# A change to a kernel

A Trainium2 kernel in raw Bass. Each change is traced through the code before it is run; then its result is given, and at the end why.

## The inputs

From the reference program:

~~~python
D_MODEL = 1024
BATCH = 1
SEQ = 256
DEPTH = 2
HEAD_DIM = 64
MIX_WIDTH = D_MODEL
MOBA_HEADS = 6
MLSTM_HEADS = 4
SWA_Q_HEADS = 6
SWA_KV_HEADS = 2
MOBA_WIDTH = MOBA_HEADS * HEAD_DIM
MLSTM_WIDTH = MLSTM_HEADS * HEAD_DIM
SWA_Q_WIDTH = SWA_Q_HEADS * HEAD_DIM
SWA_KV_WIDTH = SWA_KV_HEADS * HEAD_DIM
MOBA_BLOCK = 256
MOBA_TOPK = 3
MOBA_Q_CHUNK = 64
MLSTM_CHUNK = 64
CONV_WIDTH = 4
SWA_WINDOW = 128
ROPE_THETA = 10000.0
D_FF = 4 * D_MODEL
NORM_EPS = 1e-6
IN_SPLITS = (MOBA_WIDTH, MOBA_WIDTH, MOBA_WIDTH, SWA_Q_WIDTH, SWA_KV_WIDTH, SWA_KV_WIDTH, 2 * MLSTM_WIDTH, MLSTM_WIDTH, MLSTM_WIDTH, MLSTM_HEADS, MLSTM_HEADS)
IN_WIDTH = sum(IN_SPLITS)
GRID_W = 64
NA_HEADS = 8
NA_HEAD_DIM = 64
NA_WIN_ROWS = 8
NA_WIN_COLS = 16
NA_QCOL_BLOCK = NA_WIN_COLS
NA_KCOL_BLOCK = 2 * NA_WIN_COLS
SW_HEADS = 8
SW_KV_HEADS = 2
SW_HEAD_DIM = 64
SW_WINDOW = 128
SW_BLOCK = 128
REL_BUCKETS = 32
REL_MAX_DIST = 128
D_FF_2 = 2816
N_BRANCHES = 2
EPS = 1e-6
NEG = -1e30
def setup_inputs(seed=0):
    out = dict(first_inputs(seed))
    for name, value in second_inputs(seed + 1).items():
        if name != "x":
            out[name + "_2"] = value
    return out
def setup_inputs(seed=0):
    import zlib
    import numpy as np
    out = dict(_drawn_inputs(seed))
    spreads = {}
    factors = {'conv_b': 4.1,
     'igate_b': 8.0,
     'mlstm_norm': 4.509,
     'moba_q_norm': 8.0,
     'moba_k_norm': 8.0,
     'swa_q_norm': 8.0,
     'swa_k_norm': 8.0,
     'swa_sinks': 3.648,
     'ffn1_norm_2': 4.041,
     'mix_norm_2': 4.414,
     'b_gate_2': 8.0,
     'na_q_norm_2': 8.0,
     'na_k_norm_2': 8.0,
     'na_rpb_2': 8.0,
     'sw_q_norm_2': 8.0,
     'sw_k_norm_2': 8.0,
     'sw_sink_2': 8.0,
     't5_rel_table_2': 8.0,
     'ffn2_norm_2': 4.126}
    for name, (base, spread) in spreads.items():
        noise = np.random.default_rng([zlib.crc32(name.encode()), seed]).standard_normal(out[name].shape)
        drawn = base * np.exp(spread * noise) if base else spread * noise
        out[name] = __import__('jax').numpy.asarray(drawn.astype(out[name].dtype))
    for name, factor in factors.items():
        out[name] = (out[name] * factor).astype(out[name].dtype)
    return out
~~~

## The kernel

This version passes the check below. Parts that the changes do not touch are left out, as marked.

~~~python
from contextlib import ExitStack
import numpy as np
import concourse.bass as bass
from concourse import mybir
from concourse.alu_op_type import AluOpType as ALU
F32 = mybir.dt.float32
F32R = mybir.dt.float32r
ACT = mybir.ActivationFunctionType
X = mybir.AxisListType.X
P = 128
S = 256
T = S // P
D = 1024
DC = D // P
DEPTH = 2
HD = 64
EPS = 1e-6
MASK = 1e30
HIGHEST = 3.0e38
FF1 = 4 * D
MOBA, LSTM, SWA, SWA_KV = 6, 4, 6, 2
WINDOW1 = 128
TAPS = 4
# ... lines 24 to 28 left out
ZXQK, ZXI, ZXF, ZMV, ZSV, ZXV, ZXO = (sum(WIDTH1[m] for m in ORDER1[:ORDER1.index(n)])
                                      for n in ("xqk", "xi", "xf", "mv", "sv", "xv", "xo"))
QK1 = 2 * MOBA + SWA + SWA_KV
GRID_W = 64
GRID_H = S // GRID_W
NA, SW, SW_KV = 8, 8, 2
NA_ROWS, NA_COLS = 8, 16
RPB_H, RPB_W = 2 * NA_ROWS - 1, 2 * NA_COLS - 1
WINDOW2 = 128
BUCKETS, MAX_DIST = 32, 128
FF2 = 2816
NAW, SWQW, SWKVW = NA * HD, SW * HD, SW_KV * HD
IN2 = 3 * NAW + SWQW + 2 * SWKVW + 2 * D
ZQA, ZKA, ZVA = 0, NAW, 2 * NAW
ZQS = 3 * NAW
ZKS = ZQS + SWQW
ZVS = ZKS + SWKVW
ZG = ZVS + SWKVW
REL = 2 * S
SWA_ORDER = [h + k * (SWA // SWA_KV) for h in range(SWA // SWA_KV) for k in range(SWA_KV)]
SW_ORDER = [h + k * (SW // SW_KV) for h in range(SW // SW_KV) for k in range(SW_KV)]
HALF = 1024
SLAB = 2 * HALF
RAW, RING = 3, 4
PROBS = 4
TAIL = 3
AHEAD = 3
GROUP = 512
# ... lines 57 to 60 left out
def groups(width):
    return [(c, min(GROUP, width - c)) for c in range(0, width, GROUP)]
def by_columns(name, rows, c0, w):
    chunks = rows // P
    n = HALF // w
    while chunks % n or (chunks // n) % 2 and chunks // n > 1:
        n -= 1
    return [(name, list(range(k, k + n)), c0, w) for k in range(0, chunks, n)]
def by_rows(name, order):
    return [(name, [k], 0, D) for k in order]
IN2_GROUPS = groups(ZG) + [(ZG + c, w) for c, w in groups(2 * D)]
Y_AT = 4
OUT_ORDER = [0, 1, 2, 5, 6, 7, 3, 4]
def plan1():
    plan = []
    for c0, w in groups(IN1):
        plan += by_columns("w_in", D, c0, w)
    plan += by_rows("w_out", OUT_ORDER)
    for c0, w in groups(FF1):
        plan += by_columns("w_up", D, c0, w)
    return plan + by_rows("w_down", range(FF1 // P))
def plan2():
    plan = []
    def ffn(n):
        for c0, w in groups(FF2):
            plan.extend(by_columns(f"ffn{n}_w_gate_2", D, c0, w))
            plan.extend(by_columns(f"ffn{n}_w_up_2", D, c0, w))
        plan.extend(by_rows(f"ffn{n}_w_down_2", range(FF2 // P)))
# ... lines 89 to 102 left out
    def __init__(self):
        self.unit = 0
        self.made = 0
        self.fills = {}
        self.release = {}
        self.turns = 0
        self.marks = {}
    def fill(self, bank, released_by=None):
        n = self.fills[bank] = self.fills.get(bank, 0) + 1
        before = self.release.get(bank)
        self.release[bank] = released_by
        return n, before
    def mark(self, name, n=1):
        self.marks[name] = self.marks.get(name, 0) + n
        return self.marks[name]
def build(nc, a, out):
    ctx = ExitStack()
    with ctx:
        at = [-(-nc.sbuf_base // 64) * 64]
        def sb(name, shape, dt=F32, offset=None):
            size = 4 * int(np.prod(shape[1:]))
            if offset is None:
                offset = at[0]
                at[0] += -(-size // 32) * 32
            return nc.alloc_sbuf_tensor_at(name, shape, dt, offset=offset)
        def sem(name):
            return ctx.enter_context(nc.semaphore(name))
# ... lines 130 to 173 left out
        def over(name, shape):
            t = sb(name, shape, offset=o[0])
            o[0] += 4 * int(np.prod(shape[1:]))
            return t
# ... lines 178 to 217 left out
        acc = [ctx.enter_context(nc.psum_tensor(f"acc{i}", [P, GROUP], F32)) for i in range(4)]
        sc = [ctx.enter_context(nc.psum_tensor(f"sc{i}", [P, GROUP], F32)) for i in range(2)]
        tp = [ctx.enter_context(nc.psum_tensor(f"tp{i}", [P, GROUP], F32)) for i in range(2)]
        const_in = sem("const_in")
        x_in = sem("x_in")
        t5_dram = nc.dram_tensor("t5_by_distance", [SW, REL], F32).ap()
        na_skew = nc.dram_tensor("na_skew", [DEPTH, P, T, NA, S], F32).ap()
# ... lines 225 to 232 left out
        t5_skew = nc.dram_tensor("t5_skew", [P, T, SW, S], F32).ap()
# ... lines 234 to 255 left out
        def wait(eng, what):
            if what is not None:
                eng.wait_ge(what[0], what[1])
        def tick(eng, b, chain, ins):
            ins.then_inc(chain, 1)
            eng.wait_ge(chain, b.mark("chain"))
# ... lines 262 to 339 left out
            def step():
                n = units.pop(0)
                if n == 0:
                    for w in before:
                        wait(pe, w)
                wait(pe, need(n))
                pe.wait_ge(s["unit_lo"], first + n + 1)
                products(b, plan, first + n, hi, lo, [acc[i] for i in banks], n == 0, n == n_units - 1, 0)\
                    .then_inc(s["units_used"], 1)
            return step
        def stream_done(b, banks, n_units):
            b.unit += n_units
            return [(acc_full[i], b.mark(f"acc_full{i}")) for i in banks[:-1]] + [(s["units_used"], b.unit)]
        def turn_fills(b):
            for f in range(DC // 2):
                b.turns += 1
                q = b.mark("tp") - 1
                bank = q % 2
                n, before = b.fill(("tp", bank), (s["turn_lo"], b.turns))
                yield f, bank, n, before, b.turns
        def pe_turn(pe, b, src, need):
            fills = list(turn_fills(b))
            def do(n):
                for f, bank, _, before, k in fills[:n]:
                    wait(pe, need(f))
                    wait(pe, before)
                    for i in range(2):
                        for t in range(T):
                            c = 2 * f + i
                            mm = nc.tensor.transpose(tp[bank][:, i * S + t * P:i * S + (t + 1) * P],
                                                     src(t, c), ident[:, :])
                    mm.then_inc(tp_full[bank], 1)
                del fills[:n]
            return do
        def turned(b, turn, per=2, last=None):
            last = b.turns if last is None else last
            def need(n):
                if n in (3 - per, 4 - per):
                    turn(1)
                return (s["turn_lo"], last - 3 + n * per // 2)
            return need
        def act_turn(act, b, gain):
            fills = list(turn_fills(b))
            def do(n):
                for f, bank, k, _, _ in fills[:n]:
                    act.wait_ge(tp_full[bank], k)
                    for i in range(2):
                        c = 2 * f + i
                        g = 1.0 if gain is None else pcol[:, gain + c:gain + c + 1]
                        ins = nc.scalar.activation(a_hi[:, c, :], tp[bank][:, i * S:(i + 1) * S], ACT.Identity,
                                                   scale=g)
                    ins.then_inc(s["turn_hi"], 1)
                del fills[:n]
# ... lines 393 to 395 left out
            def do(n):
                for f, bank, _, _, k in fills[:n]:
                    dve.wait_ge(s["turn_hi"], k)
                    for i in range(2):
                        c = 2 * f + i
                        g = 1.0 if gain is None else pcol[:, gain + c:gain + c + 1]
                        ins = nc.vector.scalar_tensor_tensor(out=a_lo[:, c, :], in0=tp[bank][:, i * S:(i + 1) * S],
                                                             scalar=g, in1=a_hi[:, c, :].bitcast(F32),
                                                             op0=ALU.mult, op1=ALU.subtract)
                    ins.then_inc(s["turn_lo"], 1)
                del fills[:n]
            return do
        def act_next(b, split, turn, more=0):
            split(b.unit + 1)
            turn(2)
            split(b.unit + more + 2)
            turn(1)
            split(b.unit + more + 3)
            turn(1)
        def dve_next(b, split, add, turn):
            split(b.unit + 1)
            if add is not None:
                add(3)
            turn(1)
            if add is not None:
                add(1)
            turn(1)
            split(b.unit + 2)
            turn(1)
            split(b.unit + 3)
            turn(1)
        def act_norm(act, b, need):
            wait(act, need)
            for t in range(T):
                ins = nc.scalar.activation(work[:, t * D:(t + 1) * D], x[:, t, :], ACT.Square,
                                           accum_out=ss2[:, t:t + 1])
            ins.then_inc(s["ssx_ready"], 1)
            b.mark("norm")
        def dve_norm(dve, b):
            n = b.mark("norm")
            dve.wait_ge(s["ssx_ready"], n)
            nc.vector.tensor_scalar(ms2[:, :], ss2[:, :], 1.0 / D, EPS, ALU.mult, ALU.add).then_inc(s["msx_ready"], 1)
        def zero_halves(kz):
            nc.gpsimd.memset(kz[HD:P, :, 0, :], 0.0)
            nc.gpsimd.memset(kz[0:HD, :, 1, :], 0.0).then_inc(s["kz_ready"], 1)
        def pool_norm(pool, b):
            n = b.mark("norm")
            pool.wait_ge(s["msx_ready"], n)
            nc.gpsimd.tensor_tensor(rstd[:, :], ms2[:, :], half[:, 0:T], ALU.pow).then_inc(s["rstd_ready"], 1)
        def dve_add_x(dve, b, scale, n_units):
            banks = list(enumerate(stream_done(b, range(4), n_units)))
            def do(k):
                for i, full in banks[:k]:
                    wait(dve, full)
                    n, t = i // T, i % T
                    xs = x[:, t, n * GROUP:(n + 1) * GROUP]
                    nc.vector.scalar_tensor_tensor(out=xs, in0=acc[i][:, :], scalar=scale, in1=xs, op0=ALU.mult,
                                                   op1=ALU.add).then_inc(s["x_new"], 1)
                    b.mark("x_new")
                del banks[:k]
            return do
        def released_x(b):
            m = b.marks.get("x_new", 0)
            return [(s["x_new"], m + 1 + i) for i in range(4)]
        def layer_end(eng, name, b):
            eng.sem_inc(layer_done, 1)
            eng.wait_ge(go[name], 1)
            eng.sem_clear(go[name])
        blk = ctx.enter_context(nc.Block())
        BASE = (("pcol1", pcol1), ("ident", ident), ("neg_half", half))
        CONSTS = ((pcol2, "pcol2"), (rope_c, "rope_c"), (rope_s, "rope_s"), (mask_m, "mask_m"), (mask_s, "mask_s"),
                  (pick, "pick"), (mask_n, "mask_n"), (ones, "ones"), (onehot, "onehot"))
        n_const = len(CONSTS) + 2
        STAGES = 4
# ... lines 470 to 515 left out
        def x_need(b, to_come=0):
            k = b.marks.get("x_new", 0) + to_come
            return lambda f: (s["x_new"], k - 2 + 2 * (f // 2))
        def x_chunk(t, c):
            return x[:, t, c * P:(c + 1) * P]
        GCOL_AT = 7
        QK_GROUP = (QK1 * HD - 1) // GROUP
        CONV_AFTER = (ZXF + LSTM - 1) // GROUP + 1
# ... lines 524 to 553 left out
            def turn_heads(n):
                for f, bank, _, before in fills[:n]:
                    wait(pe, before)
                    for i in range(2):
                        for t in range(T):
                            c = (2 * f + i) * P
                            mm = nc.tensor.transpose(tp[bank][:, i * S + t * P:i * S + (t + 1) * P],
                                                     qk[:, t, c:c + P], ident[:, :])
                    mm.then_inc(tp_full[bank], 1)
                del fills[:n]
            def beside(i):
                if i != GCOL_AT:
                    return
                wait(pe, gcol_before)
                pe.wait_ge(s["gate_rows"], 1)
                for t in range(T):
                    for j in range(2):
                        c = (2 * t + j) * LSTM
                        mm = nc.tensor.transpose(acc[gcol_bank][:, c:c + LSTM], g_row[:, j, t * P:(t + 1) * P],
                                                 ident[0:LSTM, 0:LSTM])
                mm.then_inc(acc_full[gcol_bank], 1)
# ... lines 575 to 577 left out
            def chunk_ready(n):
                if n == Y_AT:
                    pe.wait_ge(s["y_ready"], 1)
                    wait(pe, before)
                    for i in range(2):
                        for t in range(T):
                            mm = nc.tensor.transpose(tp[bank][:, i * S + t * P:i * S + (t + 1) * P],
                                                     lstm_h[:, t, i * P:(i + 1) * P], ident[:, :])
                    mm.then_inc(tp_full[bank], 1)
                return (s["pair_lo"], min(n, OUT_ORDER.index(3)) + 1)
# ... lines 588 to 605 left out
        def hidden_fills(b, width):
            for f in range(width // (2 * P)):
                k = b.mark("hid")
                q = b.mark("tp") - 1
                bank = q % 2
                n, before = b.fill(("tp", bank), (s["hid_lo"], k))
                yield f, bank, n, before, k
        def pe_hidden(pe, b, g, width):
            pe.wait_ge(s["act_ready"], b.mark("act_ready"))
            for f, bank, n, before, k in hidden_fills(b, width):
                wait(pe, before)
                for i in range(2):
                    for t in range(T):
                        c = (2 * f + i) * P
                        mm = nc.tensor.transpose(tp[bank][:, i * S + t * P:i * S + (t + 1) * P],
                                                 act_out[g % 2][:, t, c:c + P], ident[:, :])
                mm.then_inc(tp_full[bank], 1)
        def act_hidden(act, b, g, width):
            for f, bank, n, before, k in hidden_fills(b, width):
                act.wait_ge(tp_full[bank], n)
                c = g * (GROUP // P) + 2 * f
                nc.scalar.activation(h_hi[:, c:c + 2, :], tp[bank][:, :].rearrange("p (c s) -> p c s", s=S),
                                     ACT.Copy).then_inc(s["hid_hi"], 1)
        def dve_hidden(dve, b, g, width):
            for f, bank, n, before, k in hidden_fills(b, width):
                dve.wait_ge(s["hid_hi"], k)
                c = g * (GROUP // P) + 2 * f
                nc.vector.tensor_tensor(h_lo[:, c:c + 2, :], tp[bank][:, :].rearrange("p (c s) -> p c s", s=S),
                                        h_hi[:, c:c + 2, :].bitcast(F32), ALU.subtract).then_inc(s["hid_lo"], 1)
        def next_tp(b, released_by):
            q = b.mark("tp") - 1
            bank = q % 2
            n, before = b.fill(("tp", bank), released_by)
            return bank, n, before
        def conv_fill(b):
            return next_tp(b, (s["conv_seen"], b.mark("conv")))
        def gate_fill(b):
            return next_tp(b, (s["gates_seen"], 1))
        def heads_fill(b):
            return next_tp(b, (s["heads_t"], b.mark("heads")))
        def gcol_fill(b):
            _, before = b.fill(("acc", 0), (s["gcol_ready"], 1))
            return 0, b.mark("acc_full0"), before
        def y_fill(b):
            k = b.mark("pair")
            return (*next_tp(b, (s["pair_lo"], k)), k)
        HEADS1 = []
# ... lines 653 to 667 left out
        def head_fills(b, heads):
            soft = [i for i, h in enumerate(heads) if h["kind"] != "lstm"]
            plan = []
            for i, h in enumerate(heads):
# ... lines 672 to 684 left out
                elif i % 2 == 0:
                    pair = b.mark("pair")
                    bank = 2 + (pair - 1) % 2
                    _, before = b.fill(("acc", bank), (s["pair_lo"], pair))
                    e["o"] = (bank, b.mark(f"acc_full{bank}"), before)
                    e["pair"] = pair
                else:
                    e["o"] = plan[-1]["o"]
                    e["pair"] = plan[-1]["pair"]
                plan.append(e)
            return plan
        def pe_heads(pe, b, heads, after_two=None, beside=None):
            fills = head_fills(b, heads)
            hT, kz, probT = (hT1, kz1, probT1) if heads is HEADS1 else (hT2, kz2, probT2)
            z = z1 if heads is HEADS1 else z2
            full = heads is HEADS2
            n = len(heads)
            def scores(i):
                h = heads[i]
                bank, k, before = fills[i]["sc"]
                q, kk = hT[:, h["q"], :], kz[:, h["k"], h["half"], :]
                pe.wait_ge(s["heads_t"], 7 if full else 2 if i < 4 else 4 if i < MOBA else 5)
                if i == 0:
                    pe.wait_ge(s["kz_ready"], 1)
                if h["kind"] == "lstm":
                    if h["h"] == 0:
                        pe.wait_ge(s["silu_conv"], 3)
                    dbank, dk, dbefore = fills[i]["d"]
                    wait(pe, dbefore)
                    nc.tensor.matmul(acc[dbank][:, 0:P], pick[:, h["h"], :], g_u[:, 0:P], start=True, stop=True)
                    nc.tensor.matmul(acc[dbank][:, P:3 * P], pick[:, h["h"], :], g_u[:, :], start=True,
                                     stop=True).then_inc(acc_full[dbank], 1)
                wait(pe, before)
                if full:
                    nc.tensor.matmul(sc[bank][:, 0:S], q[:, 0:P], kk, start=True, stop=True)
                    nc.tensor.matmul(sc[bank][:, S:2 * S], q[:, P:S], kk, start=True, stop=True)\
                        .then_inc(sc_full[bank], 1)
                else:
                    nc.tensor.matmul(sc[bank][:, 0:P], q[:, 0:P], kk[:, 0:P], start=True, stop=True)
                    nc.tensor.matmul(sc[bank][:, P:3 * P], q[:, P:S], kk, start=True, stop=True)\
                        .then_inc(sc_full[bank], 1)
            def turn(i):
                bank, k, before = fills[i]["tp"]
                pe.wait_ge(s["prob_ready"], i + 1)
                wait(pe, before)
                blocks = 4 if full else 3
                src = prob[i % PROBS]
                for j in range(blocks):
                    frm = (j % 2) * 2 + j // 2 if full else j
                    mm = nc.tensor.transpose(tp[bank][:, j * P:(j + 1) * P], src[:, frm * P:(frm + 1) * P],
                                             ident[:, :])
                mm.then_inc(tp_full[bank], 1)
            def values(i):
                h = heads[i]
                bank, k, before = fills[i]["o"]
                pT = probT[:, (i % 2) * GROUP:(i % 2 + 1) * GROUP]
                pe.wait_ge(s["probT_ready"], i + 1)
                if i == 0 and not full:
                    pe.wait_ge(s["z_act"], 2 * len(groups(IN1)))
                v = [z[:, t, h["v"]:h["v"] + HD] for t in range(T)]
                if h["kind"] == "lstm":
                    m = h["h"]
                    if m == 0:
                        wait(pe, before)
                    ob = acc[bank][:, :].rearrange("p (t h d) -> p t h d", t=T, d=HD)
                    nc.tensor.matmul(ob[:, 0, m, :], pT[:, 0:P], v[0], start=True, stop=True)
                    nc.tensor.matmul(ob[:, 1, m, :], pT[:, P:2 * P], v[0], start=True, stop=False)
                    mm = nc.tensor.matmul(ob[:, 1, m, :], pT[:, 2 * P:3 * P], v[1], start=False, stop=True)
                    if m == LSTM - 1:
                        mm.then_inc(acc_full[bank], 1)
                    return
                if h["half"] == 0:
                    wait(pe, before)
                p0 = h["half"] * HD
                ob = acc[bank][p0:p0 + HD, 0:S]
                if full:
                    nc.tensor.matmul(ob, v[0], pT[:, 0:S], start=True, stop=False)
                    mm = nc.tensor.matmul(ob, v[1], pT[:, S:2 * S], start=False, stop=True)
                else:
                    nc.tensor.matmul(ob, v[0], pT[:, 0:S], start=True, stop=False)
                    mm = nc.tensor.matmul(ob[:, P:S], v[1], pT[:, 2 * P:3 * P], start=False, stop=True)
                if h["half"] == 1:
                    mm.then_inc(acc_full[bank], 1)
            for i in range(PROBS):
                scores(i)
                if i == 1 and after_two is not None:
                    after_two()
            for i in range(n + 1):
                if i < n:
                    turn(i)
                if i >= 1:
                    values(i - 1)
                if beside is not None:
                    beside(i)
                if i + PROBS < n:
                    scores(i + PROBS)
        def dve_heads(dve, b, heads, beside=None):
            fills = head_fills(b, heads)
            full = heads is HEADS2
            n = len(heads)
            tiles = [slice(0, S), slice(S, 2 * S)] if full else [slice(0, P), slice(P, 3 * P)]
            dve.wait_ge(s["sink_ready"], 1)
            def first(i):
                h, p = heads[i], i % PROBS
                bank, k, before = fills[i]["sc"]
                if i >= PROBS:
                    tb, tk, _ = fills[i - PROBS]["tp"]
                    dve.wait_ge(tp_full[tb], tk)
                if h["kind"] == "lstm":
                    dbank, dk, _ = fills[i]["d"]
                    dve.wait_ge(acc_full[dbank], dk)
                    nc.vector.tensor_tensor(prob[p][:, 0:3 * P], acc[dbank][:, 0:3 * P], mask_m[:, :],
                                            ALU.add).then_inc(s["d_seen"], 1)
                    return
                dve.wait_ge(sc_full[bank], k)
                for t in range(T):
                    extra = h["bias"][:, t, h["h"], :] if full else h["mask"][:, tiles[t]]
                    start = HIGHEST if h["sink"] is None else nsink[:, h["sink"]:h["sink"] + 1]
                    ins = nc.vector.tensor_tensor_reduce(prob[p][:, tiles[t]], sc[bank][:, tiles[t]], extra, 1.0,
                                                         start, ALU.add, ALU.min, nmx[:, p, t:t + 1])
                ins.then_inc(s["score_seen"], 1)
            def second(i):
                h, p = heads[i], i % PROBS
                dve.wait_ge(s["exp_done"], i + 1)
                if h["kind"] == "lstm":
                    bank, k, before = fills[i]["sc"]
                    dve.wait_ge(sc_full[bank], k)
                    for t in range(T):
                        ins = nc.vector.scalar_tensor_tensor(out=prob[p][:, tiles[t]], in0=sc[bank][:, tiles[t]],
                                                             scalar=HD ** -0.5, in1=prob[p][:, tiles[t]],
                                                             op0=ALU.mult, op1=ALU.mult,
                                                             accum_out=den[:, t, h["h"]:h["h"] + 1])
                    ins.then_inc(s["prob_ready"], 1)
                    return
                total = esum
                if h["sink"] is not None:
                    tick(dve, b, dve_chain, nc.vector.tensor_tensor(tot[:, p, :], esum[:, p, :], esink[:, p, :],
                                                                    ALU.add))
                    total = tot
                tick(dve, b, dve_chain, nc.vector.reciprocal(rinv[:, p, :], total[:, p, :]))
                for t in range(T):
                    ins = nc.vector.tensor_scalar(prob[p][:, tiles[t]], prob[p][:, tiles[t]], rinv[:, p, t:t + 1],
                                                  None, ALU.mult)
                ins.then_inc(s["prob_ready"], 1)
            def pair(i):
                h = heads[i]
                if h["kind"] == "lstm" or h["half"] == 0:
                    return
                bank = fills[i]["o"][0]
                k = fills[i]["pair"]
                dve.wait_ge(s["pair_hi"], k)
                nc.vector.tensor_tensor(a_lo[:, h["chunk"], :], acc[bank][:, 0:S],
                                        a_hi[:, h["chunk"], :].bitcast(F32), ALU.subtract).then_inc(s["pair_lo"], 1)
            for i in range(n + 5):
                if i < n:
                    first(i)
                if beside is not None:
                    beside(i)
                if 2 <= i < n + 2:
                    second(i - 2)
                if i >= 5:
                    pair(i - 5)
        def sinks(heads):
            r = R_SINK if heads is HEADS1 else R2_SINK
            return prow[:, r:r + 8]
        def act_heads(act, b, heads, beside=None):
            fills = head_fills(b, heads)
            full = heads is HEADS2
            n = len(heads)
            tiles = [slice(0, S), slice(S, 2 * S)] if full else [slice(0, P), slice(P, 3 * P)]
            used = 2 * S if full else 3 * P
            probT = probT2 if full else probT1
            def exps(i):
                h, p = heads[i], i % PROBS
                if h["kind"] == "lstm":
                    act.wait_ge(s["d_seen"], h["h"] + 1)
                    for t in range(T):
                        m = gcol[:, t, 0, h["h"]:h["h"] + 1]
                        ins = nc.scalar.activation(prob[p][:, tiles[t]], prob[p][:, tiles[t]], ACT.Exp, bias=m,
                                                   scale=-1.0)
                    ins.then_inc(s["exp_done"], 1)
                    return
                soft = sum(g["kind"] != "lstm" for g in heads[:i + 1])
                act.wait_ge(s["score_seen"], soft)
                if h["sink"] is not None:
                    sk = sinks(heads)[:, h["sink"]:h["sink"] + 1]
                    nc.scalar.activation(esink[:, p, :], nmx[:, p, :], ACT.Exp, bias=sk)
                for t in range(T):
                    ins = nc.scalar.activation(prob[p][:, tiles[t]], prob[p][:, tiles[t]], ACT.Exp, scale=-1.0,
                                               bias=nmx[:, p, t:t + 1], accum_out=esum[:, p, t:t + 1])
                ins.then_inc(s["exp_done"], 1)
            def copy(i):
                bank, k, _ = fills[i]["tp"]
                act.wait_ge(tp_full[bank], k)
                nc.scalar.copy(probT[:, (i % 2) * GROUP:(i % 2) * GROUP + used], tp[bank][:, 0:used]).then_inc(s["probT_ready"], 1)
            def pair(i):
                h = heads[i]
                if h["kind"] == "lstm" or h["half"] == 0:
                    return
                bank, k, _ = fills[i]["o"]
                act.wait_ge(acc_full[bank], k)
                nc.scalar.activation(a_hi[:, h["chunk"], :], acc[bank][:, 0:S], ACT.Copy).then_inc(s["pair_hi"], 1)
            for i in range(n + 5):
                if i < n:
                    exps(i)
                if beside is not None:
                    beside(i)
                if 3 <= i < n + 3:
                    copy(i - 3)
                if i >= 5:
                    pair(i - 5)
        FILLS1 = (0, 3, 1, 4, 2)
        TYPES1 = ((0, MOBA, 0), (MOBA, SWA, 2), (MOBA + SWA, MOBA, 1), (2 * MOBA + SWA, SWA_KV, 3))
        RUNS2 = ((0, ZQA, 2 * NA), (2 * NA, ZQS, SW + SW_KV))
        TYPES2 = ((ZQA, NA), (ZKA, NA), (ZQS, SW), (ZKS, SW_KV))
        def by_head(t):
            return t.rearrange("p t (h d) -> p t h d", d=HD)
        def base_const(eng):
            eng.wait_ge(x_in, 16 * T)
            eng.wait_ge(base_in, 16 * len(BASE))
        def copy_heads(hT, kz, f, q_fills, src, tiles):
            if f < q_fills:
                return nc.scalar.copy(hT[:, 2 * f:2 * f + 2, :], src[:, :].rearrange("p (c s) -> p c s", s=S))
            j = 2 * (f - q_fills)
            for i in range(2):
                rows = slice(i * HD, (i + 1) * HD)
                ins = nc.scalar.copy(kz[rows, j:j + tiles, i, :],
                                     src[rows, 0:tiles * S].rearrange("p (c s) -> p c s", s=S))
            return ins
        def act_layer1(act, l):
            b = Book()
            act.dma_start(prow[:, 0:R1], a["prow1"][bass.ds(l, 1)].rearrange("o p n -> (o p) n")
                          .broadcast_to([P, R1])).then_inc(s["rows_in"], 16)
            zero = [0] * RAW
            def split(to):
                act_split(act, b, l, PLAN1, zero, USES1, to)
            act.wait_ge(s["cols_ready"], 1)
            act_next(b, split, act_turn(act, b, C_LN1))
            split(b.unit + RING)
            act_norm(act, b, None)
            for g, (c0, w) in enumerate(groups(IN1)):
                n = len(by_columns("", D, c0, w))
                if g == CONV_AFTER + 1:
                    for f in range(2):
                        bank, k, _ = conv_fill(b)
                        act.wait_ge(tp_full[bank], k)
                        nc.scalar.copy(xT[:, 2 * f:2 * f + 2, :], tp[bank][:, :].rearrange("p (c s) -> p c s", s=S))\
                            .then_inc(s["conv_seen"], 1)
                    gate_fill(b)
                    split(b.unit + 1 + AHEAD)
                    act.wait_ge(s["gate_abs"], 1)
                    tick(act, b, act_chain, nc.scalar.activation(g_e[:, :], g_e[:, :], ACT.Exp))
                    nc.scalar.activation(g_e[:, :], g_e[:, :], ACT.Ln, bias=1.0).then_inc(s["gate_ln"], 1)
                split(b.unit + n + AHEAD)
                full = stream_done(b, (2 * (g % 2), 2 * (g % 2) + 1), n)
                if g == 0:
                    act.wait_ge(s["rstd_ready"], 1)
                for t in range(T):
                    wait(act, full[t])
                    nc.scalar.activation(z1[:, t, c0:c0 + w], acc[2 * (g % 2) + t][:, 0:w], ACT.Identity,
                                         scale=rstd[:, t:t + 1]).then_inc(s["z_act"], 1)
                if g == QK_GROUP:
                    act.wait_ge(s["z_act"], 2 * (g + 1))
                    nc.scalar.activation(sq1[:, :, :], z1[:, :, 0:QK1 * HD], ACT.Square).then_inc(s["sq_ready"], 1)
            act.wait_ge(s["z_act"], 2 * len(groups(IN1)))
            for f in FILLS1:
                bank, k, _ = heads_fill(b)
                act.wait_ge(tp_full[bank], k)
                copy_heads(hT1, kz1, f, 3, tp[bank], 2).then_inc(s["heads_t"], 1)
            gcol_fill(b)
            def beside(i):
                if i == TAPS + 3:
                    zxo = z1[:, :, ZXO:ZXO + LSTM * HD]
                    nc.scalar.activation(zxo, zxo, ACT.Sigmoid).then_inc(s["xo_ready"], 1)
                    act.wait_ge(s["conv_done"], TAPS)
                    nc.scalar.activation(conv_sig[:, :, :], hT1[:, 6:10, :], ACT.Sigmoid)\
                        .then_inc(s["sig_conv"], 1)
                if i == GCOL_AT + 4:
                    act.wait_ge(s["gcol_ready"], 1)
                    nc.scalar.activation(floor[:, :, :], gcol[:, :, 1, :], ACT.Exp).then_inc(s["floor_ready"], 1)
            act_heads(act, b, HEADS1, beside)
            split(b.unit + Y_AT + AHEAD)
            bank, n, _, k = y_fill(b)
            act.wait_ge(tp_full[bank], n)
            nc.scalar.activation(a_hi[:, 3:5, :], tp[bank][:, :].rearrange("p (c s) -> p c s", s=S), ACT.Copy)\
                .then_inc(s["pair_hi"], 1)
            split(b.unit + DC)
            stream_done(b, range(4), DC)
            b.mark("x_new", 4)
            act_next(b, split, act_turn(act, b, C_LN2))
            split(b.unit + RING)
            act_norm(act, b, (s["x_new"], b.marks["x_new"]))
            gs = groups(FF1)
            for g, (c0, w) in enumerate(gs):
                n = len(by_columns("", D, c0, w))
                split(b.unit + n + AHEAD)
                full = stream_done(b, (2 * (g % 2), 2 * (g % 2) + 1), n)
                if g == 0:
                    act.wait_ge(s["rstd_ready"], 2)
                if g >= 2:
                    act.wait_ge(s["act_ready"], g - 1)
                for t in range(T):
                    wait(act, full[t])
                    ins = nc.scalar.activation(act_out[g % 2][:, t, :], acc[2 * (g % 2) + t][:, 0:w], ACT.Relu,
                                               scale=rstd[:, t:t + 1])
                ins.then_inc(s["relu_out"], 1)
                if g:
                    act_hidden(act, b, g - 1, gs[g - 1][1])
            act_hidden(act, b, len(gs) - 1, gs[-1][1])
            split(len(PLAN1))
            layer_end(act, "act", b)
        def dve_layer1(dve, l):
            b = Book()
            nc.vector.tensor_copy(pcol[:, 0:C1], pcol1[:, bass.ds(l, 1), :].rearrange("p o n -> p (o n)"))\
                .then_inc(s["cols_ready"], 1)
            dve.wait_ge(s["cols_ready"], 1)
            def split(to):
                dve_split(dve, b, PLAN1, to)
            dve_next(b, split, None, dve_turn(dve, b, C_LN1))
            split(b.unit + RING)
            dve_norm(dve, b)
            for g, (c0, w) in enumerate(groups(IN1)):
                n = len(by_columns("", D, c0, w))
                if g == CONV_AFTER + 1:
                    conv_fill(b), conv_fill(b)
                    bank, k, _ = gate_fill(b)
                    dve.wait_ge(tp_full[bank], k)
                    nc.vector.tensor_scalar(g_in[:, :], tp[bank][0:LSTM, 0:S], pcol[0:LSTM, C_IB:C_IB + 1], None, ALU.add)
                    nc.vector.tensor_scalar(g_f[:, :], tp[bank][0:LSTM, S:2 * S], pcol[0:LSTM, C_FB:C_FB + 1], None,
                                            ALU.add).then_inc(s["gates_seen"], 1)
                    dve.wait_ge(s["gates_seen"], 1)
                    nc.vector.scalar_tensor_tensor(out=g_e[:, :], in0=g_f[:, :], scalar=-1.0, in1=g_f[:, :], op0=ALU.mult,
                                                   op1=ALU.min).then_inc(s["gate_abs"], 1)
                split(b.unit + min(2, n) + AHEAD)
                if g == 1:
                    dve.wait_ge(const_in, 16 * n_const)
                    dve.wait_ge(s["rows_in"], 16)
                    gain = prow[:, 0:4 * HD].rearrange("p (y d) -> p y d", d=HD)
                    for t in range(T):
                        nc.vector.tensor_tensor(rope_gc[:, t], rope_c[:, t], gain, ALU.mult)
                        for i in range(2):
                            to, frm = slice(i * 32, i * 32 + 32), slice(32 - i * 32, 64 - i * 32)
                            ins = nc.vector.tensor_tensor(rope_gs[:, t, :, to], rope_s[:, t, :, to], gain[:, :, frm],
                                                          ALU.mult)
                    ins.then_inc(s["tables_ready"], 1)
                    nc.vector.tensor_scalar(nsink[:, 0:SWA], prow[:, R_SINK:R_SINK + SWA], -1.0, None, ALU.mult)\
                        .then_inc(s["sink_ready"], 1)
                if g == QK_GROUP + 1:
                    m = T * QK1
                    dve.wait_ge(s["sq_ready"], 1)
                    tick(dve, b, dve_chain, nc.vector.tensor_reduce(ssq[:, 0:m].rearrange("p (t h) -> p t h", t=T),
                                                                    by_head(sq1[:, :, :]), X, ALU.add))
                    nc.vector.tensor_scalar(msq[:, 0:m], ssq[:, 0:m], 1.0 / HD, EPS, ALU.mult, ALU.add)\
                        .then_inc(s["ms_ready"], 1)
                if g == CONV_AFTER:
                    dve.wait_ge(s["rope_a_ready"], 1)
                    dve.wait_ge(s["rope_b_ready"], 1)
                    nc.vector.tensor_tensor(qk[:, :, :], qk[:, :, :], qk_b[:, :, :], ALU.add)\
                        .then_inc(s["rope_sum"], 1)
                split(b.unit + n + AHEAD)
                if g == QK_GROUP + 1:
                    dve.wait_ge(s["z_act"], 2 * (QK_GROUP + 1))
                    dve.wait_ge(s["tables_ready"], 1)
                    for h0, nh, y in TYPES1:
                        for t in range(T):
                            ins = nc.vector.tensor_tensor(by_head(qk[:, :, :])[:, t, h0:h0 + nh, :],
                                                          by_head(z1[:, :, 0:QK1 * HD])[:, t, h0:h0 + nh, :],
                                                          rope_gc[:, t, y:y + 1, :].broadcast_to([P, nh, HD]), ALU.mult)
                    ins.then_inc(s["rope_a_ready"], 1)
                if g == CONV_AFTER:
                    dve.wait_ge(s["rope_sum"], 1)
                    dve.wait_ge(s["rsh_ready"], 1)
                    qh = qk[:, :, :].rearrange("p t (h d) -> p (t h) d", d=HD)
                    nc.vector.tensor_tensor(qh, qh, rstd_h[:, 0:T * QK1].unsqueeze(2).broadcast_to([P, T * QK1, HD]),
                                            ALU.mult).then_inc(s["qk_ready"], 1)
                stream_done(b, (2 * (g % 2), 2 * (g % 2) + 1), n)
            for f in range(5):
                heads_fill(b)
            bank, gcol_full, _ = gcol_fill(b)
            def lstm_inputs(i):
                if i == 0:
                    dve.wait_ge(s["conv_seen"], 2)
                if i < TAPS:
                    for c in range(4):
                        wcol = pcol[:, C_CONV + c * TAPS + TAPS - 1 - i:C_CONV + c * TAPS + TAPS - i]
                        if i == 0:
                            ins = nc.vector.tensor_scalar(hT1[:, 6 + c, :], xT[:, c, :], wcol,
                                                          pcol[:, C_CONVB + c:C_CONVB + c + 1], ALU.mult, ALU.add)
                        else:
                            if c == 0:
                                dve.wait_ge(s["conv_done"], i)
                            ins = nc.vector.scalar_tensor_tensor(out=hT1[:, 6 + c, i:S], in0=xT[:, c, 0:S - i],
                                                                 scalar=wcol, in1=hT1[:, 6 + c, i:S], op0=ALU.mult,
                                                                 op1=ALU.add)
                    ins.then_inc(s["conv_done"], 1)
                if i == 4:
                    dve.wait_ge(s["gate_ln"], 1)
                    tick(dve, b, dve_chain, nc.vector.scalar_tensor_tensor(
                        out=g_f[:, :], in0=g_f[:, :], scalar=0.0, in1=g_e[:, :], op0=ALU.min, op1=ALU.subtract))
                    tick(dve, b, dve_chain, nc.vector.tensor_tensor_scan(g_cum[:, :], ones[:, :], g_f[:, :], 0.0,
                                                                         ALU.mult, ALU.add))
                if i == 5:
                    tick(dve, b, dve_chain, nc.vector.tensor_tensor(g_u[:, :], g_in[:, :], g_cum[:, :],
                                                                    ALU.subtract))
                    tick(dve, b, dve_chain, nc.vector.tensor_tensor_scan(g_m[:, :], g_u[:, :], g_u[:, :], 0.0,
                                                                         ALU.max, ALU.max))
                if i == 6:
                    nc.vector.tensor_scalar(g_row[:, 0, :], g_m[:, :], -1.0, None, ALU.mult)
                    nc.vector.scalar_tensor_tensor(out=g_row[:, 1, :], in0=g_cum[:, :], scalar=-1.0, in1=g_m[:, :],
                                                   op0=ALU.mult, op1=ALU.subtract).then_inc(s["gate_rows"], 1)
                if i == GCOL_AT + 3:
# ... lines 1096 to 1187 left out
        def pool_end(pool):
            pool.wait_ge(layer_done, 3)
            pool.sem_clear(range(min(nums), max(nums) + 1))
            for e in go.values():
                pool.sem_inc(e, 1)
# ... lines 1193 to 1214 left out
            def split(to):
                act_split(act, b, l, PLAN2, base, USES2, to)
# ... lines 1217 to 1243 left out
            def split(to):
                dve_split(dve, b, PLAN2, to)
# ... lines 1246 to 1272 left out
        def z2_released(g):
            if g < PLAIN2:
                return [(s["z_act"], g + 1), (s["z_dve"], g + 1)]
            k = PLAIN2 + 2 * (g - PLAIN2)
            return [(s["z_dve"], k + 1), (s["z_dve"], k + 2)]
        TILES2 = [c + i * P for c in (ZQA, ZQS, ZKA) for i in range(4)] + [ZKS]
        HEADS_AFTER = PLAIN2 + 2
# ... lines 1280 to 1322 left out
            def split(to):
                act_split(act, b, l, PLAN2, base, USES2, to)
# ... lines 1325 to 1378 left out
            def split(to):
                dve_split(dve, b, PLAN2, to)
# ... lines 1381 to 1478 left out
        def _(pe):
            base_const(pe)
            with pe.Fori(0, DEPTH):
                pe_layer1(pe)
            nc.tensor.matmul(acc[0][0:SW, :], t5_tab[:, :], onehot[:, :], start=True, stop=True).then_inc(t5_read, 1)
            pe.wait_ge(t5_row, 1)
            with pe.Fori(0, DEPTH):
                pe_layer2(pe)
        @blk.scalar
        def _(act):
            base_const(act)
            with act.Fori(0, DEPTH) as l:
                act_layer1(act, l)
            act.wait_ge(skewed, 16 * DEPTH * GRID_H * GRID_H)
            with act.Fori(0, DEPTH) as l:
                act_layer2(act, l)
        @blk.vector
        def _(dve):
            base_const(dve)
            with dve.Fori(0, DEPTH) as l:
                dve_layer1(dve, l)
            dve.wait_ge(t5_read, 1)
            nc.vector.tensor_copy(t5_rel[:, :], acc[0][0:SW, :]).then_inc(t5_row, 1)
            with dve.Fori(0, DEPTH) as l:
                dve_layer2(dve, l)
            dve.sem_inc(x_final, 1)
# ... lines 1505 to 1526 left out
    def by_tile(v):
        return np.ascontiguousarray(v.reshape(T, P, *v.shape[1:]).swapaxes(0, 1))
# ... lines 1529 to 1548 left out
def reordered(w, axis, first, order):
    idx = np.arange(w.shape[axis])
    idx[first:first + len(order) * HD] = (first + np.array(order)[:, None] * HD + np.arange(HD)).ravel()
    return np.take(w, idx, axis)
def slabs(plan, weights):
    outs = np.zeros((DEPTH, len(plan) // 2, P, 2, HALF), np.float32)
    for u, (name, chunks, c0, w) in enumerate(plan):
        k0 = chunks[0]
        part = weights[name][:, k0 * P:(k0 + len(chunks)) * P, c0:c0 + w]
        part = part.reshape(DEPTH, len(chunks), P, w).transpose(0, 2, 1, 3)
        outs[:, u // 2, :, u % 2, :len(chunks) * w] = part.reshape(DEPTH, P, len(chunks) * w)
    return outs.reshape(-1, P, SLAB)
def columns(*parts):
    return np.concatenate([v.reshape(DEPTH, -1, P).transpose(2, 0, 1) for v in parts], 2)
def kernel(**inputs):
# ... lines 1564 to 1588 left out
    aps = {k: nc.dram_tensor(f"in_{k}", v.shape, mybir.dt.from_np(v.dtype), kind="ExternalInput").ap()
           for k, v in arrays.items()}
    out = nc.dram_tensor("out_x", (1, S, D), F32, kind="ExternalOutput").ap()
# ... lines 1592 to 1595 left out
~~~

## The check

Each version is built for the chip and then run in the instruction-level simulator with its race detector on. The run must end, and the outputs must be finite and agree with the reference within bounds. A version can fail by a data race, a semaphore race, a deadlock, NaN or inf, wrong values, a read of memory that it has not written, or a refusal by the build. The simulator fills memory that was never written with NaN and refuses most reads of bytes that still belong to an earlier tile.

## Change 1, to the kernel above

~~~diff
--- before.py
+++ after.py
@@ -884,15 +884,15 @@
                 bank, k, _ = fills[i]["o"]
                 act.wait_ge(acc_full[bank], k)
                 nc.scalar.activation(a_hi[:, h["chunk"], :], acc[bank][:, 0:S], ACT.Copy).then_inc(s["pair_hi"], 1)
-            for i in range(n + 5):
+            for i in range(n + 4):
                 if i < n:
                     exps(i)
                 if beside is not None:
                     beside(i)
                 if 3 <= i < n + 3:
                     copy(i - 3)
-                if i >= 5:
-                    pair(i - 5)
+                if i >= 4:
+                    pair(i - 4)
         FILLS1 = (0, 3, 1, 4, 2)
         TYPES1 = ((0, MOBA, 0), (MOBA, SWA, 2), (MOBA + SWA, MOBA, 1), (2 * MOBA + SWA, SWA_KV, 3))
         RUNS2 = ((0, ZQA, 2 * NA), (2 * NA, ZQS, SW + SW_KV))
~~~

### Trace

1. The one hunk is the drive loop of `act_heads`. `range(n + 5)` becomes `range(n + 4)`, and `pair(i - 5)` under `i >= 5` becomes `pair(i - 4)` under `i >= 4`. It touches ACT's reads of `acc[2]`/`acc[3]`, its writes of `a_hi[:, chunk, :]`, the `acc_full` waits, `pair_hi`, and how often ACT's `beside(i)` runs. `dve_heads` keeps `range(n + 5)` and `pair(i - 5)`.

2. Coverage. HEADS2 has NA + SW = 16 heads. The old trips were 0..20 with pair(0)..pair(15); the new trips are 0..19 with pair(0) at 4 and pair(15) at 19. `copy` runs under `3 <= i < n + 3`, so copy(15) falls at 18 and survives. No pair or copy is lost.

3. Does `copy` still precede the pair that needs it? `values(j)` waits `probT_ready >= j + 1`, raised by copy(j) at ACT trip j+3. Pair(j) is now at trip j+4. For j = 1: copy(1) at trip 4, pair(1) at trip 5. The margin is one trip.

4. Can ACT block in pair(j) on something it would only do later? PE issues `turn(j+1)` before `values(j)`, and that turn waits `prob_ready >= j + 2`. It comes from DVE `second(j+1)` at DVE trip j+3, which waits `exp_done >= j + 2`, raised by ACT exps(j+1) at trip j+1. First trips, j = 1: second(2) at DVE trip 4, exps(2) at ACT trip 2. Both precede ACT trip 5.

5. DVE must reach trip j+3. There it runs first(j+3), whose scores PE issued by its trip j-1, and the `tp_full` wait for turn(j-1). It also ran pair(j-3) at trip j+2, waiting on ACT pair(j-3), now at ACT trip j+1. At j = 7, DVE trip 9 has pair(4), a half-0 return; pair(5) at trip 10 waits for ACT pair(5), now at trip 9. DVE never needs ACT's pair(j).

6. Bank reuse: `values` at half 0 waits for `pair_lo` two pairs earlier, since `bank = 2 + (pair - 1) % 2`. For j = 7 (pair 4) that is pair 2, head 3, finished by DVE at trip 8, after ACT pair(3) at trip 7. ACT is at trip 11 when it waits for pair 4, so no cycle forms. The full `tp` release lines are left out; a turn reusing the bank of turn(j-1) would need copy(j-1), already done at trip j+2.

7. The layer-1 side work. ACT `beside` acts at i = TAPS + 3 = 7 and GCOL_AT + 4 = 11. Trip 7 waits `conv_done` 4, produced at DVE trip 3. Trip 11 waits `gcol_ready`; the DVE block for it begins at GCOL_AT + 3 = 10, its body left out. Newly ahead of beside(11) is pair(6), a half-0 return; the last real one is pair(5) at trip 9. It needs values(5) in PE trip 6, before PE's gcol transposes at PE trip 7. No loop arises.

8. Is an ACT `beside` call lost? Yes: beside(20), with n = 16. In layer 1 that call does nothing, as only 7 and 11 are tested. The `act_heads` call in `act_layer2` is left out, so whether it has a `beside` that acts at trip 20 cannot be read.

9. Could PE's side work in layer 2 wait for an ACT beside that now sits behind a pair? PE beside(j) comes before scores(j+4), which feeds first(j+4) and exps(j+4). Thus for j+4 < 16 PE beside(j) cannot wait on ACT beside(j+4) or later even in the old order. Only the tail, j = 13 and 15, lacks this protection, and its lines are left out.

10. Races on the data. Pair(j) reads `acc[bank]` after `act.wait_ge(acc_full[bank], k)`, incremented on the half-1 matmul; the Trainium skill's tensor-engine page says matmuls complete in program order, so half 0 has landed too. DVE reads the same bank only after `dve.wait_ge(s["pair_hi"], k)`, so the two readers do not collide. PE refills behind `pair_lo`. The count of `pair_hi` rises in the same order; none of these waits moved off its instruction.

11. Does the earlier `a_hi` write overtake a reader? Old contents were read by the PE products of the input stream, issued before these value matmuls; `acc_full` therefore covers them. DVE's earlier `a_hi` reads precede `turn_lo`, which the stream waited for. DVE's `a_lo` subtraction follows `pair_hi`.

12. Weighing: the printed lines give one trip of slack at every pair, all pairs remain, and each access is guarded by its own semaphore. The riskiest access is ACT's earlier read of `acc[2 + ...]`, closed by `act.wait_ge(acc_full[bank], k)`. The remaining doubt is layer 2's unseen side work, if any, at trip 20 and in the tail. The forecast is that the version passes.

Verdict before the run: it passes the check (chance of passing: 86 in 100).

### Result

The version passed the check.

## Why change 1 passed

A near version deadlocked:

~~~text
DeadlockException: Deadlock detected!
simulate(): machine quiescent with 22 timeline(s) still parked — deadlock:
  core 0 I-5397: parked on SemWait { wait: SyncWait { sync_type: semaphore, id: 172, ant_name: Some("score_seen"), wait_mode: sem_ge_imm, wait_value: Some(8), wait_reg: None }, receive_overhead_ns: 8 }
  core 0 I-7027: parked on SemWait { wait: SyncWait { sync_type: semaphore, id: 178, ant_name: Some("pair_hi"), wait_mode: sem_ge_imm, wait_value: Some(1), wait_reg: None }, receive_overhead_ns: 7 }
[cut]
~~~

From that version to this one:

~~~diff
--- before.py
+++ after.py
@@ -885,5 +885,5 @@
                 act.wait_ge(acc_full[bank], k)
                 nc.scalar.activation(a_hi[:, h["chunk"], :], acc[bank][:, 0:S], ACT.Copy).then_inc(s["pair_hi"], 1)
-            for i in range(n + 6):
+            for i in range(n + 4):
                 if i < n:
                     exps(i)
@@ -892,6 +892,6 @@
                 if 3 <= i < n + 3:
                     copy(i - 3)
-                if i >= 6:
-                    pair(i - 6)
+                if i >= 4:
+                    pair(i - 4)
         FILLS1 = (0, 3, 1, 4, 2)
         TYPES1 = ((0, MOBA, 0), (MOBA, SWA, 2), (MOBA + SWA, MOBA, 1), (2 * MOBA + SWA, SWA_KV, 3))
~~~

The easiest break would be ACT reaching `pair(j)` before the work feeding it could finish. `values(j)` needs `probT_ready` at `j + 1`, raised by `copy(j)` in ACT trip j+3 under `if 3 <= i < n + 3`. PE's earlier `turn(j+1)` needs `exps(j+1)` from ACT trip j+1. Both precede `pair(j)` at trip j+4, so `act.wait_ge(acc_full[bank], k)` can be met.

The other limit is on lateness. DVE runs `pair(j)` at the end of trip j+5, where it waits for `pair_hi`, and `first(j+6)` only follows. ACT must therefore issue `pair(j)` before `exps(j+6)`. With `if i >= 4:` and `pair(i - 4)` it does so one trip earlier than the starting kernel, which met the limit exactly.

With `pair(i - 6)`, ACT `pair(1)` comes at the end of trip 7, behind `exps(7)`. DVE parks in trip 6 on `pair_hi` at 1, before `first(7)`; ACT parks in `exps(7)` on `score_seen` at 8. Those are the two printed waits. That the eighth soft head is head 7 is likely, since the head order is not printed. The deciding rule, a circular wait between two in-order streams, comes from the code, and the message confirms it.

On a chip. No chip run of this version is shown, and a pass in the simulator leaves that open.

The trace in hindsight. The forecast was right. Steps 3 to 5 decided it: `copy(j)` at j+3 and `exps(j+1)` at j+1 both precede `pair(j)` at j+4.

Step 5, "DVE never needs ACT's pair(j)", is false as worded: DVE waits for it in trip j+5 through `dve.wait_ge(s["pair_hi"], k)`. DVE's work is free of it only up to that wait at the end of trip j+5. That later need sets the limit the near version broke.

Step 9, "Only the tail, j = 13 and 15", is false: `if i + PROBS < n` fails for PE trips 12 to 16.

Steps 7 to 9 rested on partly unprinted side work and head order, step 6 on unprinted `tp` releases, step 11 on the unprinted stream wait. The pass settles these doubts for the simulator only.

To carry over. When a step is shifted in one engine's software-pipelined loop, bound it on both sides: after the steps its inputs need on that engine, and before that engine's first wait on work another engine issues only after consuming the shifted step's result.
